# A change to a kernel

A Trainium2 kernel in Tile. Each change is traced through the code before it is run; then its result is given, and at the end why.

## The inputs

From the reference program:

~~~python
D_MODEL = 1024
BATCH = 1
SEQ = 2048
DEPTH = 2
DEC_BATCH = 8
DEC_SEQ = 4
PAST_LEN = 4096
PAGE_SIZE = 128
N_A_LAYERS = DEPTH // 2
N_B_LAYERS = DEPTH - N_A_LAYERS
EXPAND = 2
BRANCH_WIDTH = EXPAND * D_MODEL
A_HEADS = 4
A_KEY_WIDTH = D_MODEL // 2
A_HEAD_DK = A_KEY_WIDTH // A_HEADS
A_HEAD_DV = BRANCH_WIDTH // A_HEADS
A_GATE_RANK = 16
A_GATE_NORMALIZER = 16.0
A_CHUNK = 64
A_IN_WIDTH = 2 * A_KEY_WIDTH + 2 * BRANCH_WIDTH + A_GATE_RANK
B_HEAD_DIM = 64
B_HEADS = BRANCH_WIDTH // B_HEAD_DIM
B_KV_HEADS = 4
B_GROUP = B_HEADS // B_KV_HEADS
B_KV_WIDTH = B_KV_HEADS * B_HEAD_DIM
B_IN_WIDTH = 2 * BRANCH_WIDTH
WINDOW = 128
SWA_BLOCK = 128
ROPE_THETA = 10000.0
RMS_EPS = 1e-6
kernel_name = 'yoco_gla_swa_sink_decoder_step'
_drawn_inputs = setup_inputs
def setup_inputs(seed: int = 0) -> dict:
    key = jax.random.key(seed)
    ks = jax.random.split(key, 24)
    def nrm(k, shape, scale):
        return jax.random.normal(k, shape, jnp.float32) * scale
    win_buf = min(WINDOW, PAST_LEN)
    return {
        'x_prompt': nrm(ks[0], (BATCH, SEQ, D_MODEL), 1.0),
        'x_sample': nrm(ks[1], (DEC_BATCH, DEC_SEQ, D_MODEL), 1.0),
        'state_gla': nrm(ks[2], (N_A_LAYERS, DEC_BATCH, A_HEADS, A_HEAD_DK, A_HEAD_DV), 0.5),
        'cache_swa_k': nrm(ks[3], (DEC_BATCH, win_buf, B_KV_HEADS, B_HEAD_DIM), 1.0),
        'cache_swa_v': nrm(ks[4], (DEC_BATCH, win_buf, B_KV_HEADS, B_HEAD_DIM), 1.0),
        'a_norm': 1.0 + nrm(ks[5], (N_A_LAYERS, D_MODEL), 0.02),
        'a_w_in': nrm(ks[6], (N_A_LAYERS, D_MODEL, A_IN_WIDTH), D_MODEL ** -0.5),
        'a_w_gate2': nrm(ks[7], (N_A_LAYERS, A_GATE_RANK, A_KEY_WIDTH), A_GATE_RANK ** -0.5),
        'a_b_gate': nrm(ks[8], (N_A_LAYERS, A_KEY_WIDTH), 0.1),
        'a_out_norm': 1.0 + nrm(ks[9], (N_A_LAYERS, A_HEAD_DV), 0.02),
        'a_w_out': nrm(ks[10], (N_A_LAYERS, BRANCH_WIDTH, D_MODEL), BRANCH_WIDTH ** -0.5),
        'kv_norm': 1.0 + nrm(ks[11], (D_MODEL,), 0.02),
        'w_k': nrm(ks[12], (D_MODEL, B_KV_WIDTH), D_MODEL ** -0.5),
        'w_v': nrm(ks[13], (D_MODEL, B_KV_WIDTH), D_MODEL ** -0.5),
        'k_norm': 1.0 + nrm(ks[14], (B_HEAD_DIM,), 0.02),
        'b_norm': 1.0 + nrm(ks[15], (N_B_LAYERS, D_MODEL), 0.02),
        'b_w_in': nrm(ks[16], (N_B_LAYERS, D_MODEL, B_IN_WIDTH), D_MODEL ** -0.5),
        'b_q_norm': 1.0 + nrm(ks[17], (N_B_LAYERS, B_HEAD_DIM), 0.02),
        'b_sinks': nrm(ks[18], (N_B_LAYERS, B_HEADS), 0.5),
        'b_w_out': nrm(ks[19], (N_B_LAYERS, BRANCH_WIDTH, D_MODEL), BRANCH_WIDTH ** -0.5),
    }
def setup_inputs(seed=0):
    import zlib
    import numpy as np
    out = dict(_drawn_inputs(seed))
    spreads = {}
    factors = {'a_out_norm': 5.524,
     'kv_norm': 2.755,
     'k_norm': 2.936,
     'b_norm': 8.0,
     'b_q_norm': 8.0,
     'b_sinks': 58.857}
    for name, (base, spread) in spreads.items():
        noise = np.random.default_rng([zlib.crc32(name.encode()), seed]).standard_normal(out[name].shape)
        drawn = base * np.exp(spread * noise) if base else spread * noise
        out[name] = __import__('jax').numpy.asarray(drawn.astype(out[name].dtype))
    for name, factor in factors.items():
        out[name] = (out[name] * factor).astype(out[name].dtype)
    return out
~~~

## The kernel

This version passes the check below. Parts that the changes do not touch are left out, as marked.

~~~python
from contextlib import ExitStack
import numpy as np
import concourse.bass as bass
import concourse.tile as tile
from concourse import mybir
from concourse.masks import make_identity
F32 = mybir.dt.float32
F16 = mybir.dt.float16
BF16 = mybir.dt.bfloat16
U8 = mybir.dt.uint8
AF = mybir.ActivationFunctionType
ALU = mybir.AluOpType
# ... lines 13 to 15 left out
P = 128
D = 1024
SEQ = 2048
NCH = SEQ // P
NBL = 4
KT = D // P
# ... lines 22 to 24 left out
NKV = 4
GRP = 8
NS, TS = 8, 4
SMP = NS * TS
# ... lines 29 to 37 left out
SST = 1.0
SOG = 16.0
OSC = 1.0 / (SOG * SW)
SWB = 256.0
OSCB = 1.0 / (4.0 * SWB)
OA = SQ * SST
VB = 8.0
PB = 1024.0
NW = 12
NG = 2
SMC = 3
# ... lines 49 to 55 stand in the diff
    nc = tc.nc
    ctx = ExitStack()
    with ctx:
        cp = ctx.enter_context(tc.tile_pool(name="cp", bufs=1))
        sb = ctx.enter_context(tc.tile_pool(name="sb", bufs=2))
        ps = ctx.enter_context(tc.tile_pool(name="ps", bufs=1, space=PSUM))
        dr = ctx.enter_context(tc.tile_pool(name="dr", bufs=1, space=DRAM))
        _body(tc, nc, cp, sb, ps, dr, i, o)
def _body(tc, nc, cp, sb, ps, dr, i, o):
    uniq = [0]
    def nm(s):
        uniq[0] += 1
        return f"{s}_{uniq[0]}"
    def T(tag, shape, dt, bufs=None):
        return sb.tile(shape, dt, tag=tag, name=nm(tag), **({} if bufs is None else {"bufs": bufs}))
    def PT(tag, shape, dt=F32, bufs=1):
        return ps.tile(shape, dt, tag=tag, name=nm(tag), bufs=bufs)
# ... lines 73 to 105 left out
    def gain(t, src, load):
        load(t, src.rearrange("(k p) -> p k", p=P))
# ... lines 108 to 113 left out
    rtd = dr.tile([P, NCH, 4, HD], F32, tag="rtd", name="rtd")
    ogd = [dr.tile([P, 2, BW], F16, tag=f"ogd{c}", name=f"ogd{c}") for c in range(NCH)]
    ogd2 = [dr.tile([P, 2, 2, D], F16, tag=f"oge{c}", name=f"oge{c}") for c in range(NCH)]
    wfd = [dr.tile([P, 8, 2, 512], F16, tag=f"wf{n}", name=f"wf{n}") for n in range(7)]
    ud = [dr.tile([P, 2, D], F16, tag=f"ud{c}", name=f"ud{c}") for c in range(NCH - 4, NCH)]
    hd = [dr.tile([P, D], F32, tag=f"hd{c}", name=f"hd{c}") for c in range(NCH)]
    def weave(main, fill):
        main, fill = list(main), list(fill)
        done = 0
        for n, f in enumerate(main):
            f()
            upto = len(fill) * (n + 1) // len(main)
            for g in fill[done:upto]:
                g()
            done = upto
        for g in fill[done:]:
            g()
    def run(steps):
        for f in steps:
            f()
    def mix(a, b):
        out = []
        weave([lambda f=f: out.append(f) for f in a], [lambda f=f: out.append(f) for f in b])
        return out
    def behind(steps, n):
        def one(f):
            with tc.high_priority(offset=-n):
                f()
        return [lambda f=f: one(f) for f in steps]
# ... lines 143 to 156 left out
    class Unit:
        def __init__(self, parts, ncol, gs, kts, groups=0):
            self.ncol, self.t, self.pre, self.groups = ncol, None, None, groups
            self.parts, self.gs, self.kts = parts, gs, list(kts)
        def steps(self):
            if self.pre is not None:
                return [self.fetch]
            return [lambda half=half: self.load(half) for half in range(2)]
        def convert(self, half, dst):
            ncol, gs = self.ncol, self.gs
            nk = 512 // ncol
            raw = T("wraw", [P, 512], F32, 3)
            for n, (off, w, src) in enumerate(self.parts):
# ... lines 170 to 185 left out
        def load(self, half):
            if self.t is None:
                self.t = T("W", [P, 2, 1024], F16, NW)
            self.convert(half, lambda hl: self.t[:, hl, half * 512 : half * 512 + 512])
        def prepare(self):
            uniq[0] += 1
            self.pre = dr.tile([P, 2, 1024], F16, tag=f"pre{uniq[0]}", name=f"pre{uniq[0]}")
            def one(half):
# ... lines 194 to 197 left out
        def fetch(self):
            self.t = T("W", [P, 2, 1024], F16, NW)
            nc.sync.dma_start(self.t, self.pre)
        def __call__(self, k, hl, s):
            return self.t.rearrange("p z (k c) -> p z k c", c=self.ncol)[:, hl, k, s]
    ALL = slice(0, None)
    class Cols:
# ... lines 205 to 210 left out
        def steps(self):
            return [f for u in self.units for f in u.steps()]
        def prepare(self):
            return [f for u in self.units for f in u.prepare()]
        def __call__(self, kt, hl, s=ALL):
            return self.units[kt // self.per](kt % self.per, hl, s)
        def cols(self, n):
            return [lambda kt, hl, x=x: self(kt, hl, slice(x * P, (x + 1) * P)) for x in range(n)]
    PASSES = ((0, 0), (0, 1), (1, 0))
    def proj_steps(out, lhs, rhs, nk, per=4):
        todo = [(k, n, a, b) for k in range(nk) for n, (a, b) in enumerate(PASSES)]
        box = []
        def step(part):
            if not box:
                box.append(out())
            for k, n, a, b in part:
                mm(box[0], lhs(k, a), rhs(k, b), start=k == 0 and n == 0, stop=k == nk - 1 and n == 2)
        return [lambda part=todo[x : x + per]: step(part) for x in range(0, len(todo), per)], box
# ... lines 229 to 240 left out
        for half in range(2):
# ... lines 242 to 247 left out
        for hl in range(2):
# ... lines 249 to 252 left out
    uT = [T("uT", [P, KT, 2, 512], F16, 4) for _ in range(NBL)]
# ... lines 254 to 326 left out
    class Blk:
# ... lines 328 to 330 left out
        def qk_steps(self):
            out = []
            for w, at in ((self.w.q, "q"), (self.w.k, "k")):
                st, box = proj_steps(lambda: PT("pj", [P, 512], bufs=2), w, lambda k, b: uT[self.j][:, k, b, :], KT)
# ... lines 335 to 361 left out
        def vg_steps(self, c, which_=(0, 1)):
            out = []
            for which in which_:
                w = (self.w.v, self.w.g)[which]
                st, box = proj_steps(lambda: PT("pj", [P, 512], bufs=2), lambda k, a: uT[self.j][:, k, a, c * P : (c + 1) * P], w, KT)
# ... lines 367 to 378 left out
        def level_steps(self):
            def diag():
                S = self.S = T("S", [P, 512], F32, 1)
                Sv = S.rearrange("p (c t) -> p c t", t=P)
                E = T("E", [P, 512], F32, 2)
                dve.tensor_tensor(E, self.q, self.k, ALU.mult)
                X = T("X", [P, 2, 512], F16, 2)
# ... lines 386 to 391 left out
            def level(li, m):
                bt, S, qT, kT = self.bt, self.S, self.q, self.k
                NB = 256 // m
                btv = bt.rearrange("p (B z m) -> p B z m", z=2, m=m)
                ref = btv[:, :, 0, m - 1 : m].to_broadcast([P, NB, m])
                E = T("E", [P, 512], F32, 2)
                Ev = E.rearrange("p (B z m) -> p B z m", z=2, m=m)
                if m > 1:
                    pool.tensor_tensor(Ev[:, :, 0, :], ref, btv[:, :, 0, :], ALU.subtract)
                    dve.tensor_tensor(Ev[:, :, 1, :], btv[:, :, 1, :], ref, ALU.subtract)
                    act(E, E, AF.Exp, scale=1.0 / 16)
                    dve.tensor_tensor(Ev[:, :, 0, :], Ev[:, :, 0, :], kT.rearrange("p (B z m) -> p B z m", z=2, m=m)[:, :, 0, :], ALU.mult)
                    dve.tensor_tensor(Ev[:, :, 1, :], Ev[:, :, 1, :], qT.rearrange("p (B z m) -> p B z m", z=2, m=m)[:, :, 1, :], ALU.mult)
                else:
# ... lines 406 to 408 left out
                    dve.tensor_tensor(e1, e1, qT.rearrange("p (B z) -> p B z", z=2)[:, :, 1], ALU.mult)
                    act(Ev[:, :, 0, 0], kT.rearrange("p (B z) -> p B z", z=2)[:, :, 0], AF.Copy)
                X = T("X", [P, 2, 512], F16, 2)
                split((X[:, 0], X[:, 1]), E)
                pl = PT("lev", [P, 512])
                for c in range(4):
                    for n, (a, b) in enumerate(PASSES):
                        mm(
                            pl[:, c * 64 : (c + 1) * 64].rearrange("p (B m) -> p B m", m=m),
                            X[:, a, c * P : (c + 1) * P],
                            X[:, b, c * P : (c + 1) * P].rearrange("p (B z m) -> p B z m", z=2, m=m)[:, :, 1, :],
# ... lines 420 to 422 left out
                dve.copy_predicated(
                    S.rearrange("p (B z m) -> p B z m", z=2, m=m)[:, :, 1, :],
                    lvm[:, li, :].rearrange("p (B m) -> p B m", m=m),
# ... lines 426 to 428 left out
        def decay_steps(self):
            def qe_():
                E0 = T("E", [P, 512], F32, 2)
                act(E0, self.bt, AF.Exp, scale=1.0 / 16)
# ... lines 433 to 435 left out
                qe = self.qe = T("qe", [P, 2, 512], F16, NG)
                split((qe[:, 0], qe[:, 1]), E0)
            def ke_():
                E1 = T("E", [P, 512], F32, 2)
                bc = self.bt.rearrange("p (c t) -> p c t", t=P)
# ... lines 441 to 443 left out
                kx = T("X", [P, 2, 512], F16, 2)
                split((kx[:, 0], kx[:, 1]), E1)
                ke = self.ke = T("ke", [P, 2, 512], F16, NG)
                nc.sync.dma_start(ke.rearrange("p a (c d) -> p (a c) d", d=P), kx.rearrange("p a x -> p (a x)"), transpose=True)
            def sh_():
                Sh = self.Sh = T("Sh", [P, 2, 512], F16, NG)
                split((Sh[:, 0], Sh[:, 1]), self.S, SST / (SQ * SQ))
            return behind([qe_, ke_, sh_], 300)
        def chunk_steps(self, c):
            s = slice(c * P, (c + 1) * P)
            h, j = self.h, self.j
            first = j == 0 and c == 0
            last = j == NBL - 1 and c == 3
            box = {}
            def kv():
                v = self.v[c]
                pkv = PT("kv", [P, 512])
                for n, (a, b) in enumerate(PASSES):
                    mm(pkv, self.ke[:, a, s], v[:, b], start=n == 0, stop=n == 2)
                sn = T("st", [P, 512], F32, 2)
                box["old"] = state[0]
                if first:
# ... lines 466 to 468 left out
                box["sn"] = sn
            def out():
                v = self.v[c]
                po = box["po"] = PT("o", [P, 512], bufs=2)
                for n, (a, b) in enumerate(PASSES):
                    mm(po, self.Sh[:, a, s], v[:, b], start=n == 0, stop=first and n == 2)
                if not first:
                    sh = box["old"][1]
                    for n, (a, b) in enumerate(PASSES):
                        mm(po, self.qe[:, a, s], sh[:, b], start=False, stop=n == 2)
            def upd():
                sn = box["sn"]
                if last:
                    fin = T("E", [P, 512], F32, 2)
# ... lines 483 to 488 left out
            def norm():
                po = box["po"]
                og = box["og"] = T("og", [P, 512], F32, 1)
                ss = T("ss", [P, 3], F32, 4)
                act(og, po, AF.Square, accum_out=ss[:, 0:1])
                k2 = (2.0 / (DESC * SOG)) ** 2
                r = rsqrt(ss[:, 0:1], P, k2 / DV, k2 * EPS * OA * OA * DK)
                dve.scalar_tensor_tensor(og, po, r[:, 0:1], self.sg[c], ALU.mult, ALU.mult)
            return behind([kv, out, upd, norm], -20) + [lambda: spill_og(box["og"], ogd[j * 4 + c], h, pool)]
    state = [None]
    def spill_og(og, dst, h, eng):
        ot = T("ogT", [P, 2, 512], F16, 2)
        split((ot[:, 0], ot[:, 1]), og, eng=eng)
        nc.sync.dma_start(dst[:, :, h * 512 : (h + 1) * 512], ot)
    def spill_halves(og, c, g):
# ... lines 504 to 516 stand in the diff
                wide = lambda: mm(out, w(k, 0), a_[:, kts[k]], start=k == 0, stop=k == nk - 1)
                if k == 0:
                    wide()
                mm(out[:, 0, :], w(k, 1), a_[:, kts[k], 0, :], start=False, stop=False)
                if k > 0:
                    wide()
        def total(dst, x0, x1, scale):
            for a in range(x0, x1, 1):
                if a == x0 or a % 8 == 0:
                    b = min(x1, a // 8 * 8 + 8)
                    src = box[a // 8][:, a % 8 : b - a // 8 * 8]
                    d = dst[:, a - x0 : b - x0]
                    act(d, src[:, :, 1], AF.Copy, scale=scale)
                    dve.scalar_tensor_tensor(d, src[:, :, 0], scale, d, ALU.mult, ALU.add)
        return [lambda x=x, w=w: one(x, w) for x, w in enumerate(tiles)], total
# ... lines 532 to 535 left out
    ogTs = [None]
    class SampleA:
        def __init__(self, h, w):
            self.h, self.w = h, w
        def proj_steps(self):
            w = self.w
            st, total = sproj_steps([w.q, w.k] + w.v.cols(4) + w.g.cols(4), KT, lambda: uTs)
            def fin():
                self.qkv = T("sqk", [P, 6, SMP], F32, 1)
                total(self.qkv, 0, 6, DESC * SQ)
                self.sg = T("ssg", [P, 4, SMP], F32, 1)
                total(self.sg, 6, 10, 1.0)
                silu2(self.sg)
            if self.h == 0:
                st.append(lambda: glow(uTs, SMP, gls))
            return st + [fin]
        def steps(self):
# ... lines 553 to 560 left out
            def diag():
                if h == 0:
                    ogTs[0] = T("ogTs", [P, 16, 2, SMP], F16, 1)
                bx["bt"] = T("sbt", [P, SMP], F32, 1)
                logs(gls, h, SMP, rms, bx["bt"])
                qs, ks = self.qkv[:, 0, :], self.qkv[:, 1, :]
                S = bx["S"] = T("S", [96, SMP], F32, 1)
                X0 = dup3(T("ssm", [P, 2, 3, SMP], F16, 1), ks)
                X1 = dup3(T("sq2", [P, 2, 3, SMP], F16, 1), qs)
                pd = PT("lev", [P, 512])
                for n, (a, b) in enumerate(PASSES):
                    mm(pd[:96, :SMP], f(X0, a), X1[:, b, 0, :], start=n == 0, stop=n == 2)
                dve.tensor_tensor(S, pd[:96, :SMP], id3, ALU.mult)
            def level(li, m):
                bt, S = bx["bt"], bx["S"]
                qs, ks = self.qkv[:, 0, :], self.qkv[:, 1, :]
                vw = lambda t: vw_(t, m)
                btv = vw(bt)
                ref = btv[:, :, 0, m - 1 : m].to_broadcast([P, SMP // 2 // m, m])
                E = T("k1", [P, SMP], F32, 2)
                Ev = vw(E)
                dve.tensor_tensor(Ev[:, :, 0, :], ref, btv[:, :, 0, :], ALU.subtract)
                dve.tensor_tensor(Ev[:, :, 1, :], btv[:, :, 1, :], ref, ALU.subtract)
                act(E, E, AF.Exp, scale=1.0 / 16)
                dve.tensor_tensor(Ev[:, :, 0, :], Ev[:, :, 0, :], vw(ks)[:, :, 0, :], ALU.mult)
                dve.tensor_tensor(Ev[:, :, 1, :], Ev[:, :, 1, :], vw(qs)[:, :, 1, :], ALU.mult)
                X = dup3(T("ssm", [P, 2, 3, SMP], F16, 1), E)
                pl = PT("lev", [P, 512])
                pv = pl[:96, :16].rearrange("p (B m) -> p B m", m=m)
                for n, (a, b) in enumerate(PASSES):
                    mm(pv, f(X, a), vw(X[:, b, 0, :])[:, :, 1, :], start=n == 0, stop=n == 2)
                dve.copy_predicated(vw(S)[:, :, 1, :], lvs[:, li, :].rearrange("p (B m) -> p B m", m=m), pv)
            def mid():
                bt, S = bx["bt"], bx["S"]
                qs, ks = self.qkv[:, 0, :], self.qkv[:, 1, :]
                Sh = bx["Sh"] = T("Sh", [96, SMP], F16, NG)
                act(Sh, S, AF.Copy, scale=SST / (SQ * SQ))
                dve.scalar_tensor_tensor(Sh[32:64], S[32:64], SST / (SQ * SQ), Sh[32:64], ALU.mult, ALU.subtract)
                E0 = T("k1", [P, SMP], F32, 2)
                act(E0, bt, AF.Exp, scale=1.0 / 16)
# ... lines 601 to 603 left out
                qe = T("k2", [P, 2, SMP], F16, 2)
                split((qe[:, 0], qe[:, 1]), E0)
                qm = bx["qm"] = T("qe", [P, 2, NS, SMP], F16, NG)
                for a in range(2):
                    dve.tensor_tensor(qm[:, a], qe[:, a].unsqueeze(1).to_broadcast([P, NS, SMP]), bmq, ALU.mult)
            def stack():
                bt = bx["bt"]
                ks = self.qkv[:, 1, :]
                E1 = T("k1", [P, SMP], F32, 2)
                E3 = T("sq1", [P, 3, SMP], F32, 1)
                dve.tensor_tensor(b3(E1), b3(bt)[:, :, TS - 1 : TS].to_broadcast([P, NS, TS]), b3(bt), ALU.subtract)
                act(E1, E1, AF.Exp, scale=1.0 / 16)
                s3 = [P, 3, SMP]
                dve.tensor_tensor(E3, E1.unsqueeze(1).to_broadcast(s3), ks.unsqueeze(1).to_broadcast(s3), ALU.mult)
                vd = T("pst", [P, 4, 3, SMP], F32, 2)
                act(vd, self.qkv[:, 2:].unsqueeze(2).to_broadcast([P, 4, 3, SMP]), AF.Copy)
                pk = PT("tr", [96, P], bufs=2)
                pv_ = PT("tr", [96, 512], bufs=2)
# ... lines 622 to 628 left out
                vst = bx["vst"] = T("ke", [96, 512], F16, NG)
# ... lines 630 to 656 left out
            def fin():
# ... lines 658 to 667 left out
                sg = self.sg
# ... lines 669 to 673 left out
    class KV(Cols):
        def __init__(self):
            self.per = 2
            kv = NKV * HD
# ... lines 678 to 680 left out
    class GroupW:
# ... lines 682 to 685 left out
        def steps(self):
            return [f for w in self.kv + [self.q, self.g] for f in w.steps()]
# ... lines 688 to 691 left out
    UP = [4 * (m // 2) + m % 2 for m in range(8)]
    def form_steps(m):
        b, f = {}, {}
        def load():
            for n, (r, z) in enumerate(((0, 0), (0, 1), (1, 0), (1, 1))):
                t = T(("wraw", "wraw", "qT", "kT")[n], [P, 512], F32, 3 if n < 2 else 1)
                k = UP[m] + 2 * r
                nc.sync.dma_start(t, i["b_w_out"][0][k * P : (k + 1) * P, z * 512 : z * 512 + 512])
                b[r, z] = t
            f[0], f[3], f[5] = b[0, 0], b[1, 0], b[1, 1]
# ... lines 702 to 720 left out
    def some(n=2):
# ... lines 722 to 740 left out
    first = u_steps(0)
# ... lines 742 to 752 left out
    lvm = T("lvm", [P, 7, 256], U8, 1)
# ... lines 754 to 766 left out
    weave([f for c in range(4) for f in cur.vg_steps(c, (0,))] + cur.vg_steps(0, (1,)), cur.level_steps() + cur.decay_steps())
# ... lines 768 to 770 left out
    for n, (h, j) in enumerate(blocks):
        nxt = None
        if n + 1 < len(blocks):
            h2, j2 = blocks[n + 1]
            nxt = Blk(h2, j2, hw[h2])
# ... lines 776 to 785 left out
        if last:
            samp = SampleA(h, cur.w)
            for f in samp.proj_steps():
                f()
        if nxt:
            for f in nxt.qk_steps():
                f()
        if late:
            weave(cur.vg_steps(0, (1,)), [])
        if last:
            ch = [cur.chunk_steps(c) for c in range(3)]
            weave([f for c in range(1, 4) for f in cur.vg_steps(c, (0,))], ch[0] + lv[:3] + ch[1][:3] + lv[3:5] + ch[2][:3])
            run(hw[h + 1].v.steps() if h + 1 < AH else wo.steps()[4:])
            for c in range(1, 4):
                weave(cur.vg_steps(c, (1,)), (ch[c - 1][3:] if c > 1 else []) + lv[3 + c * 2 : 5 + c * 2])
            for f in ch[2][3:]:
                f()
            run(hw[h + 1].g.steps() if h + 1 < AH else wo1.steps()[8:])
        else:
            for c in range(3):
                if n == len(blocks) - 2:
                    if c == 0:
                        wo_aside()
                    more = (wo1.steps()[:8] + wo.steps()[:4])[c * 4 : c * 4 + 4]
                else:
                    more = side[c * 2 : c * 2 + 2] if n < 2 else some(PR[j])
                weave(cur.vg_steps(c + 1, (0, 1) if n else (1,)), mix(cur.chunk_steps(c) + lv[(0,3,6)[c]:(3,6,8)[c]], sparts[(0,3,7)[c]:(3,7,99)[c]]) + more)
                if j == NBL - 2 and h + 1 < AH and c == 0:
                    hw[h + 1] = head_weights(h + 1)
                    for u in hw[h + 1].qk:
                        for f in u.steps():
                            f()
            sparts = []
        if n == 0:
# ... lines 820 to 863 left out
            psk = PT("tr", [P, NKV], bufs=2)
# ... lines 865 to 867 left out
        prev_tail = cur.chunk_steps(3) + (nxt.decay_steps() if nxt else [])
        if j == NBL - 1:
            sparts = samp.steps()
            prev_tail += sparts[:4]
            del sparts[:4]
            if nxt is None:
                prev_tail += sparts
        cur = nxt
    def a_out(c):
        ot, hs = [], []
        def load():
            for q in range(4):
                ot.append(box_o["first"][:, q] if c == 0 else T(("sg", "v")[c % 2], [P, 8, P], F16, 4))
                nc.sync.dma_start(ot[q], ogd[c][:, q % 2, q // 2 * D : q // 2 * D + D], transpose=True)
        def fin(half, pp):
            cs = slice(half * 512, half * 512 + 512)
            xr = T("X", [P, 512], F32, 2)
            nc.sync.dma_start(xr, i["x_prompt"][0, c * P : (c + 1) * P, cs])
            h = T(("E", "st")[half], [P, 512], F32, 2)
            dve.scalar_tensor_tensor(h, pp, OSC, xr, ALU.mult, ALU.add)
            nc.sync.dma_start(hd[c][:, cs], h)
            hs.append(h)
            if half == 0:
                return
            cc = c % 4
            if c >= NCH - 4:
                norm_T(hs, P, lambda hl: ud[cc][:, hl], flat=True)
                return
            if cc == 0:
                uT[c // 4] = T("uT", [P, KT, 2, 512], F16, 4)
            u = uT[c // 4]
# ... lines 899 to 909 stand in the diff
            pt = PT("tr", [SMP, 512], bufs=2)
            for x in range(4):
                tp(pt[:, x * P : (x + 1) * P], t[:, x, :], idf)
            finish_s(half, pt)
        return st + [fin]
    def a_finish_s(half, pt):
        cs = slice(half * 512, half * 512 + 512)
        xr = T("X", [SMP, 512], F32, 2)
        nc.sync.dma_start(xr, xs_in[:, cs])
        h = T("st", [SMP, 512], F32, 2)
        dve.tensor_tensor(h, pt, xr, ALU.add)
        nc.sync.dma_start(hsd[:, cs], h)
        if half == 1:
            h0 = T("E", [SMP, 512], F32, 2)
            nc.sync.dma_start(h0, hsd[:, :512])
            norm_T((h0, h), SMP, lambda hl: uTs[:, :, hl, :])
    aout = [a_out(c) for c in range(NCH)]
    tail = NCH - 2
# ... lines 928 to 934 left out
    weave(prev_tail, todo)
    tags += ["qe", "ke", "Sh"]
    for c in range(lead, tail):
        aout[c + 1][0]()
        weave(aout[c][1][0] + aout[c][1][1], some(each))
        if c == 7:
            for half, w in enumerate((wo, wo1)):
                run(out_sample(w.cols(4), half, a_finish_s))
    def rope_mul(eng, t1, t2, src, ct, st):
# ... lines 944 to 947 left out
        eng.tensor_tensor(t2[:, :, :H2], src[:, :, H2:], st[:, :H2].unsqueeze(1).to_broadcast(hs), ALU.mult)
        eng.tensor_tensor(t2[:, :, H2:], src[:, :, :H2], st[:, H2:].unsqueeze(1).to_broadcast(hs), ALU.mult)
# ... lines 950 to 952 left out
    Kd = [dr.tile([P, NKV, 2, P], F16, tag=f"Kd{c}", name=f"Kd{c}") for c in range(NCH)]
    Vd = [dr.tile([P, NKV, 2, HD], F16, tag=f"Vd{c}", name=f"Vd{c}") for c in range(NCH)]
    skvd = dr.tile([P, NKV, SMP], F32, tag="skvd", name="skvd")
    KK = T("lvm", [P, NKV, 2, P], F16, 1)
    Kring = T("gl", [P, 2, 5, P], F16, 1)
    pool.memset(KK[:, :, 1, HD:], 0.0)
    class BBlk:
# ... lines 960 to 962 left out
        def steps(self):
            g, c, w = self.g, self.c, self.w
            u = uT[c // 4]
            ts = slice((c % 4) * P, (c % 4 + 1) * P)
            lhs = lambda k, a: u[:, k, a, ts]
            qst, qb = proj_steps(lambda: PT("pj", [P, 512], bufs=2), lhs, w.q, KT, 2)
            if g == 0:
                kst, kb = proj_steps(lambda: PT("tr", [P, 512], bufs=2), lhs, kvw, KT, 2)
            else:
                kst, kb = [], []
            gst, gb = proj_steps(lambda: PT("tr" if g else "pj", [P, 512], bufs=2), lhs, w.g, KT, 2)
            def q_norm():
                ss = T("ss9", [P, 8], F32, 2)
                sq = T("E", [P, 512], F32, 2)
                act(sq, qb[0], AF.Square)
                dve.tensor_reduce(ss, h3(sq), AX.X, ALU.add)
                r = rsqrt(ss, P, 1.0 / HD, EPS / DESC / DESC, 8)
                qn = T("qT", [P, 512], F32, 1)
                dve.tensor_tensor(h3(qn), h3(qb[0]), r.unsqueeze(2).to_broadcast([P, 8, HD]), ALU.mult)
                q1 = self.q1 = T("kT", [P, 512], F32, 1)
                q2 = T("S", [P, 512], F32, 1)
                rope_mul(pool, h3(q1), h3(q2), h3(qn), self.rt[:, 0, :], self.rt[:, 1, :])
                pool.tensor_tensor(q1, q1, q2, ALU.add)
            def k_load():
                n = 4 if g == 0 else 2
                self.rt = T("bt", [P, 4, HD], F32, 2)
                nc.sync.dma_start(self.rt[:, :n], rtd[:, c, :n])
            def k_norm():
# ... lines 991 to 994 left out
                jk = T("E", [P, 512], F32, 2)
                act(f3(jk[:, : NKV * HD]), pk, AF.Square)
                dve.tensor_reduce(ssk[:, :NKV], f3(jk[:, : NKV * HD]), AX.X, ALU.add)
# ... lines 998 to 1001 left out
                k3 = T("E", [P, 512], F32, 2)
                kn, t1 = f3(k3[:, : NKV * HD]), f3(k3[:, NKV * HD :])
                dve.tensor_tensor(kn, pk, r[:, :NKV].unsqueeze(2).to_broadcast([P, NKV, HD]), ALU.mult)
                t2 = f3(T("S", [P, 512], F32, 1)[:, : NKV * HD])
                rope_mul(pool, t1, t2, kn, self.rt[:, 2, :], self.rt[:, 3, :])
                pool.tensor_tensor(t1, t1, t2, ALU.add)
                if c == NCH - 1:
                    nc.sync.dma_start(o["ckp"][0], t1)
                    vf = T("E", [P, 512], F32, 2)[:, : NKV * HD]
# ... lines 1011 to 1015 left out
            def k_fetch():
                V = Vt[(g * NCH + c) % NV]
# ... lines 1018 to 1022 left out
            def gate():
                sg = self.sg = T("sg", [P, 512], F32, 4)
# ... lines 1025 to 1043 left out
        def attend_steps(self):
            g = self.g
            bx = {}
            def scores(hp):
                nk = len(self.Vs)
# ... lines 1049 to 1098 left out
            def first():
                weights()
                values(0)
            def last():
                values(1)
                og = T("wraw", [P, 512], F32, 3)
# ... lines 1105 to 1107 left out
    class SampleB:
        def __init__(self, g, w):
            self.g, self.w = g, w
        def proj_steps(self):
            w = self.w
            first = [x for v in w.kv for x in v.cols(NKV)]
            st, total = sproj_steps(w.q.cols(4) + w.g.cols(4) + first, KT, lambda: uTs)
            def fin():
                if first:
                    t = T("sq1", [P, NKV, SMP], F32, 1)
                    total(t, 8, 12, 1.0)
                    nc.sync.dma_start(skvd, t)
                self.qk = T("sqk", [P, 5, SMP], F32, 1)
                nc.sync.dma_start(self.qk[:, 0, :], skvd[:, self.g])
                total(self.qk[:, 1:], 0, 4, 1.0)
                self.sg = T("ssg", [P, 4, SMP], F32, 1)
                total(self.sg, 4, 8, 1.0)
                silu2(self.sg)
            return st + [fin]
        def steps(self):
# ... lines 1128 to 1131 left out
            def norm():
# ... lines 1133 to 1140 left out
                kv = bx["kv"] = T("skv", [N, P], F32, 1)
# ... lines 1142 to 1144 left out
            def square():
                kv, qr = bx["kv"], bx["qr"]
# ... lines 1147 to 1155 left out
            def norm_k():
                kv, rk = bx["kv"], bx["rk"]
# ... lines 1158 to 1169 left out
            def norm_q():
                qr = bx["qr"]
                dve.tensor_tensor(h3(qr), h3(qr), bx["r"][:N].unsqueeze(2).to_broadcast([N, 8, HD]), ALU.mult)
                q1 = bx["q1"] = T("Sh", [N, 512], F32, NG)
# ... lines 1174 to 1176 left out
            def split_q():
                q1 = bx["q1"]
                Qh = bx["Qh"] = T("ke", [N, GRP, 2, HD], F16, NG)
                act(Qh[:, :, 0, :], h3(q1), AF.Copy)
                dve.tensor_copy(Qh[:, :, 1, :], Qh[:, :, 0, :])
                QL = bx["QLs"] = T("Sh", [N, GRP, HD], F16, NG)
                pool.tensor_tensor(QL, h3(q1), Qh[:, :, 0, :], ALU.subtract)
            def norm_2():
                Qh, KK = bx["Qh"], bx["KK"]
                pK = PT("tr", [P, N], F16, bufs=2)
# ... lines 1187 to 1189 left out
                pQ = PT("tr", [P, GRP, N], F16, bufs=2)
# ... lines 1191 to 1194 left out
            def norm_3():
                QL = bx["QLs"]
                pL = PT("tr", [HD, GRP, N], F16, bufs=2)
# ... lines 1198 to 1202 left out
            def cache():
                kc = T("st", [P, NS, HD], F32, 2)
                nc.sync.dma_start(kc, i["cache_swa_k"][:, :, g, :].rearrange("b j d -> j b d"))
                vc = T("st", [P, NS, HD], F32, 2)
                nc.sync.dma_start(vc, i["cache_swa_v"][:, :, g, :].rearrange("b j d -> j b d"))
                KC = bx["KC"] = T("ke", [P, NS, 2, HD], F16, NG)
                split((KC[:, :, 0], KC[:, :, 1]), kc, eng=pool)
                VC = bx["VC"] = T("ke", [P, NS, 2, HD], F16, NG)
                act(vc, vc, AF.Copy, scale=VB)
                split((VC[:, :, 0], VC[:, :, 1]), vc, eng=pool)
            def cache_2():
                KC = bx["KC"]
                pKc = PT("tr", [P, NS, P], F16, bufs=2)
                for b in range(NS):
                    tp(pKc[:, b, :], KC[:, b].rearrange("p a d -> p (a d)"), idh)
                Kc = bx["Kc"] = T("Sh", [P, NS, P], F16, NG)
                act(Kc, pKc, AF.Copy)
            def att(tq):
# ... lines 1221 to 1223 left out
                pS = PT("o", [P, 160], bufs=2)
# ... lines 1225 to 1229 left out
                bs = slice(tq * 4, tq * 4 + 4)
                mm(pS[:, P:], f2(Q1[:, bs]), Kn, start=True, stop=False)
                mm(pS[:, P:], f2(Q2[:, bs]), Kn, start=False, stop=True)
                sm = bx["sm"] = T("ssm", [P, 160], F32, 1)
                mx = T("mxs", [P, 4], F32, 2)
                sk = sinkr[:, g : g + 1]
                dve.tensor_tensor_reduce(sm, pS, smask[:, tq, :], 1.0, sk, ALU.add, ALU.max, mx[:, 0:1])
                dve.tensor_scalar(mx[:, 1:2], mx[:, 0:1], -0.125, None, ALU.mult)
                act(sm, sm, AF.Exp, scale=0.125, bias=mx[:, 1:2], accum_out=mx[:, 2:3])
# ... lines 1239 to 1241 left out
                dve.tensor_scalar(sm, sm, mx[:, 2:3], None, ALU.mult)
            def att_2(tq):
                sm = bx["sm"]
                pP = PT("tr", [P, 2, P], bufs=2)
                tp(pP[:, 0, :], sm[:, :P], idf)
                tp(pP[:SMP, 1, :], sm[:, P:], idf)
# ... lines 1248 to 1250 left out
                Pc = T("ogT", [P, 2, 2, 4, GRP, TS], F16, 2)
# ... lines 1252 to 1256 left out
            def att_3(tq):
                Pc, VC, Vn = bx["Pc"], bx["VC"], bx["Vn"]
                pO = PT("kv", [P, GRP // 2, 4, TS])
                for b4 in range(4):
                    b = tq * 4 + b4
                    for pr in range(2):
                        out = pO[pr * HD : (pr + 1) * HD, :, b4, :]
                        rr = lambda t: t.rearrange("p (x z) t -> p z x t", z=2)[:, pr]
# ... lines 1265 to 1269 left out
                tk = slice(tq * 16, tq * 16 + 16)
                dve.scalar_tensor_tensor(of, pO.rearrange("p x b t -> p x (b t)"), 2.0**-22, self.sg[:, :, tk], ALU.mult, ALU.mult)
                split((smo[0][:, g * 4 : g * 4 + 4, 0, tk], smo[0][:, g * 4 : g * 4 + 4, 1, tk]), of)
            return [norm, square, norm_k, norm_q, split_q, norm_2, norm_3, cache, cache_2] + [lambda tq=tq, f=f: f(tq) for tq in range(2) for f in (att, att_2, att_3)]
    aout[NCH - 1][0]()
    weave(aout[tail][1][0] + aout[tail + 1][1][0], some(99))
    run(gw[0].kv[0].steps() + gw[0].q.steps())
    weave(aout[tail][1][1] + aout[tail + 1][1][1], [])
    run(gw[0].g.steps())
    uT[NBL - 1] = T("uT", [P, KT, 2, 512], F16, 4)
    for c in range(4):
        for hl in range(2):
            nc.sync.dma_start(uT[NBL - 1][:, :, hl, c * P : (c + 1) * P], ud[c][:, hl], transpose=True)
    pin[0] = True
# ... lines 1284 to 1306 stand in the diff
        turn[kind] += 1
        return T(tag, shape, dt, BUFS.get(tag, 2))
    class Pair:
# ... lines 1310 to 1333 stand in the diff
                whole(2, z)
                dve.tensor_tensor(a[3, z], a[3, z], a[2, z], ALU.add)
                put(2, z, a[3, z])
            def two(z):
                whole(0, z)
                dve.tensor_tensor(a[2, z], a[0, z], a[2, z], ALU.subtract)
                dve.tensor_tensor(a[0, z], a[3, z], a[0, z], ALU.subtract)
                put(3, z, a[0, z])
            def three(z):
                put(4, z, a[2, z])
            def four(z):
# ... lines 1345 to 1350 stand in the diff
            dve.scalar_tensor_tensor(d, pp, OSCB, t, ALU.mult, ALU.add)
            return d
        def y(self, c, half, pp, t):
            cs = slice(half * 512, half * 512 + 512)
            hr = T("E", [P, 512], F32, 2)
            nc.sync.dma_start(hr, hd[c][:, cs])
            dve.tensor_tensor(hr, hr, t, ALU.add)
            nc.sync.dma_start(o["y"][0, c * P : (c + 1) * P, cs], self.add("st", pp, hr))
        def steps(self, n):
            tag, w = PRODS[n]
            c0, c1 = 2 * self.p, 2 * self.p + 1
            todo = [(k, a, b) for k in range(8) for a, b in PASSES]
            box = []
            def step(part):
                if not box:
                    box.append(PT(tag, [P, 512], bufs=2))
                for x in part:
                    k, a, b = todo[x]
                    mm(box[0], self.l[n][a][:, k, :], wf[w](k, b), start=x == 0, stop=x == 23)
# ... lines 1370 to 1376 stand in the diff
                elif n == 2:
                    self.p5 = pp
                elif n == 3:
                    self.u2 = self.add("lvm", pp, self.s1)
                    self.v = self.add("E", self.p5, self.u2)
                elif n == 4:
                    self.u3 = self.add("kT", pp, self.u2)
                    self.y(c1, 1, pp, self.v)
                elif n == 5:
                    self.y(c0, 1, pp, self.v)
                else:
                    self.y(c1, 0, pp, self.u3)
            return [lambda x=x: step(range(x, x + 4)) for x in range(0, 24, 4)] + [fin]
    def b_finish_s(half, pt):
        cs = slice(half * 512, half * 512 + 512)
        hr = T("E", [SMP, 512], F32, 2)
        nc.sync.dma_start(hr, hsd[:, cs])
        y = T("st", [SMP, 512], F32, 2)
        dve.tensor_tensor(y, pt, hr, ALU.add)
        nc.sync.dma_start(o["ys"].flatten_outer_dims()[:, cs], y)
    blks = []
    parts = {}
# ... lines 1399 to 1404 stand in the diff
        if n < NKV * NCH:
            g, c = divmod(n, NCH)
            blk = BBlk(g, c, gw[g], blks[-1] if c else None)
            blks.append(blk)
            fill = blk.steps()
            parts[n] = blk.attend_steps()
            if c == (SMC if g + 1 < NKV else 0):
# ... lines 1412 to 1419 stand in the diff
        }
        nf = ORDER.count("f")
        seen = done = 0
        for x in ORDER:
            if x == "f":
                seen += 1
# ... lines 1426 to 1456 stand in the diff
        later(o[od][:, : WIN - TS], i[ca][:, TS:])
    pin[0] = False
# ... lines 1459 to 1477 stand in the diff
    for n, m in enumerate(LEVELS):
        for t in range(64):
            lv[:, n, t] = (s // (2 * m) == t // m) & (s % (2 * m) < m)
    half = HD // 2
    inv = (np.float64(10000.0) ** (-(np.arange(half, dtype=np.float32) / np.float32(half)).astype(np.float64))).astype(np.float32)
    def tables(pos):
        ang = (pos.astype(np.float32)[:, None] * inv[None, :]).astype(np.float32)
        c, s = np.cos(ang), np.sin(ang)
        return np.stack([np.concatenate([c, c], 1), np.concatenate([-s, s], 1)]).astype(np.float32)
    rope = tables(np.arange(SEQ)).reshape(2, NCH, P, HD).transpose(0, 2, 1, 3)
    t = np.arange(P)[:, None]
# ... lines 1489 to 1530 left out
def kernel(**inputs):
# ... lines 1532 to 1546 left out
    return tuple(r.results[0][f"out_{name}_dram"] for name, _ in _OUTS)
~~~

## The check

Each version is built for the chip and then run in the instruction-level simulator with its race detector on. The run must end, and the outputs must be finite and agree with the reference within bounds. A version can fail by a data race, a semaphore race, a deadlock, NaN or inf, wrong values, a read of memory that it has not written, or a refusal by the build. The simulator fills memory that was never written with NaN and refuses most reads of bytes that still belong to an earlier tile. Tile gives a tile its slot at its first write; tiles of one tag take their slots in the order in which the code first writes them, while other ready work may be reordered; a deadlock over slots is found when the kernel is built. The race detector takes semaphore waits and drains, with what follows from them, as order. Queue order serves between TensorE's matmuls and transposes, except in the row-tile case below; on another engine it does not order a compute instruction's write after an earlier compute instruction's read, whatever the distance. It also counts as data races, when nothing orders them, two engines on one PSUM bank and 32-partition quadrant, reads included; two matmuls from different row tiles of one tiling mode into one bank and quadrant; and two Pool instructions in which different Q7 cores both read or both write the same 16 partitions, the cores being counted from each operand's start partition. A wait on an engine's compute instruction covers its earlier compute instructions. Most reads of SBUF or PSUM bytes last written under another tensor's name are refused, padding included.

## Change 1, to the kernel above

~~~diff
--- before.py
+++ after.py
@@ -49,7 +49,7 @@
 NV = 5
 KL = 5
 QL = 9
-PR = (2, 4, 2, 0)
+PR = (1, 4, 2, 0)
 class Ctx:
     pass
 def build(tc, i, o):
@@ -504,13 +504,13 @@
         ot = T("ogT", [P, 2, 512], F16, 2)
         split((ot[:, 0], ot[:, 1]), og, eng=pool)
         nc.sync.dma_start(ogd2[c].rearrange("p a k x -> p (a k) x")[:, :, g * 256 : (g + 1) * 256], ot.rearrange("p a (k x) -> p (a k) x", k=2))
-    def sproj_steps(tiles, nk, act_hi_lo, kts=None):
+    def sproj_steps(tiles, nk, act_hi_lo, kts=None, bank=("pj", 2)):
         box = []
         kts = kts or list(range(nk))
         def one(x, w):
             if x % 8 == 0:
                 n = min(8, len(tiles) - x)
-                box.append(PT("pj", [P, 512], bufs=2)[:, : n * 2 * SMP].rearrange("p (x z t) -> p x z t", z=2, t=SMP))
+                box.append(PT(bank[0], [P, 512], bufs=bank[1])[:, : n * 2 * SMP].rearrange("p (x z t) -> p x z t", z=2, t=SMP))
             out = box[x // 8][:, x % 8]
             a_ = act_hi_lo()
             for k in range(nk):
@@ -899,11 +899,11 @@
             norm_T(hs, P, lambda hl: u[:, :, hl, cc * P : (cc + 1) * P])
         out = []
         for half, w in enumerate((wo, wo1)):
-            st, box = proj_steps(lambda: PT("pj", [P, 512], bufs=2), lambda k, a: ot[k // 8 * 2 + a][:, k % 8, :], w, 16)
+            st, box = proj_steps(lambda half=half: PT(("pj", "o")[half], [P, 512], bufs=2), lambda k, a: ot[k // 8 * 2 + a][:, k % 8, :], w, 16)
             out.append(st + [lambda half=half, box=box: fin(half, box[0])])
         return load, out
     def out_sample(tiles, half, finish_s, kts=None, sc=OSC):
-        st, total = sproj_steps(tiles, len(kts or range(16)), lambda: ogTs[0], kts)
+        st, total = sproj_steps(tiles, len(kts or range(16)), lambda: ogTs[0], kts, (("kv", "lev")[half], 1))
         def fin():
             t = T("ssg", [P, 4, SMP], F32, 1)
             total(t, 0, 4, sc)
@@ -1284,23 +1284,21 @@
     ORDER = "AffffffffBfAfffffffAfffAfBffff"
     PRODS = (("pj", 0), ("pj", 3), ("o", 2), ("tr", 1), ("tr", 4), ("o", 5), ("pj", 6))
     wf = {}
-    def wform_big(n, parts=1):
-        t = T("uT", [P, 8, 2, 512], F16, 4)
-        for x in range(parts):
-            ks = slice(x * 8 // parts, (x + 1) * 8 // parts)
-            nc.sync.dma_start(t[:, ks], wfd[n][:, ks])
-        wf[n] = lambda k, hl, s=ALL: t[:, k, hl, s]
-    def wform(n):
-        ts = []
-        for x in range(4):
-            t = T("W", [P, 2, 2, 512], F16, NW)
-            nc.sync.dma_start(t, wfd[n][:, 2 * x : 2 * x + 2])
-            ts.append(t)
-        wf[n] = lambda k, hl, s=ALL: ts[k // 2][:, k % 2, hl, s]
+    def wform_big(n, x, box={}):
+        if x == 0:
+            t = box[n] = T("uT", [P, 8, 2, 512], F16, 4)
+            wf[n] = lambda k, hl, s=ALL: t[:, k, hl, s]
+        ks = slice(2 * x, 2 * x + 2)
+        nc.sync.dma_start(box[n][:, ks], wfd[n][:, ks])
+    def wform(n, x, ts={}):
+        t = ts[n, x] = T("W", [P, 2, 2, 512], F16, NW)
+        nc.sync.dma_start(t, wfd[n][:, 2 * x : 2 * x + 2])
+        wf[n] = lambda k, hl, s=ALL: ts[n, k // 2][:, k % 2, hl, s]
+    quarters = lambda f, n: [lambda x=x: f(n, x) for x in range(4)]
     BUFS = {"v": 4, "sg": 4, "wraw": 3, "qT": 1, "kT": 1, "S": 1, "og": 1, "lvm": 1}
     RAW = ("v", "sg") * 4 + ("sth", "pst") * 2
     FORM = ("X", "ogT", "X", "ogT", "qe", "ke", "qe", "ke")
-    TEMP = ("wraw", "Sh", "wraw", "Sh", "wraw", "bt", "bt", "og")
+    TEMP = ("wraw", "bt", "wraw", "bt", "wraw", "og", "qT", "S")
     turn = {"raw": 0, "form": 0, "temp": 0}
     def ring(kind, tags_, shape, dt):
         tag = tags_[turn[kind] % len(tags_)]
@@ -1310,24 +1308,31 @@
         def __init__(self, p):
             self.p, self.r, self.l = p, {}, {}
         def load(self, x):
-            first = (("og", "lvm"), ("qT", "kT"), ("bt", "bt"), ("S", "sg"))[x]
+            first = (("og", "lvm"), ("qT", "kT"), ("bt", "bt"), ("S", "qe"))[x]
             ts = [T(tag, [P, 8, P], F16, BUFS.get(tag, 2)) if self.p == 0 else ring("raw", RAW, [P, 8, P], F16) for tag in first]
+            self.fetch(x, ts)
+            self.r[x] = ts
+            if x != 2:
+                self.l.setdefault({0: 0, 1: 1, 3: 6}[x], ts)
+        def fetch(self, x, ts):
             for hl in range(2):
                 nc.sync.dma_start(ts[hl], ogd2[2 * self.p + x // 2][:, hl, x % 2], transpose=True)
-            self.r[x] = ts
-            if x != 2:
-                self.l[{0: 0, 1: 1, 3: 6}[x]] = ts
         def sums(self):
             v2 = lambda t: t.rearrange("p k t -> p (k t)")
             a = {}
             def whole(x, z):
-                t = ring("temp", TEMP, [P, 512], F32)
+                if self.p == 0:
+                    tag = ("E", "wraw", "wraw", "wraw")[x]
+                    t = T(tag, [P, 512], F32, BUFS.get(tag, 2))
+                else:
+                    t = ring("temp", TEMP, [P, 512], F32)
                 hi, lo = (v2(q)[:, z * 512 : z * 512 + 512] for q in self.r[x])
                 dve.tensor_tensor(t, hi, lo, ALU.add)
                 a[x, z] = t
             def put(n, z, t):
                 if z == 0:
-                    self.l[n] = [ring("form", FORM, [P, 8, P], F16) for _ in range(2)]
+                    own = {2: ("ke", "ke"), 3: ("qe", "X"), 4: ("X", "ogT"), 5: ("ogT", "sg")}[n]
+                    self.l[n] = [T(tag, [P, 8, P], F16, BUFS.get(tag, 2)) if self.p == 0 else ring("form", FORM, [P, 8, P], F16) for tag in own]
                 split([v2(q)[:, z * 512 : z * 512 + 512] for q in self.l[n]], t)
             def one(z):
                 whole(3, z)
@@ -1345,6 +1350,8 @@
                 whole(1, z)
                 dve.tensor_tensor(a[1, z], a[1, z], a[0, z], ALU.subtract)
                 put(5, z, a[1, z])
+            if self.p == 0:
+                return [lambda f=f, z=z: f(z) for z in range(2) for f in (one, two, three, four)]
             return [lambda f=f, z=z: f(z) for f in (one, two, three, four) for z in range(2)]
         def add(self, tag, pp, t):
             d = T(tag, [P, 512], F32, BUFS.get(tag, 2))
@@ -1370,7 +1377,7 @@
             def fin():
                 pp = box[0]
                 if n == 0:
-                    self.s1 = T("st", [P, 512], F32, 2)
+                    self.s1 = T("Sh", [P, 512], F32, 2)
                     act(self.s1, pp, AF.Copy, scale=OSCB)
                 elif n == 1:
                     self.y(c0, 0, pp, self.s1)
@@ -1399,6 +1406,12 @@
     boundary = []
     pairs = [Pair(p_) for p_ in range(NCH // 2)]
     TOT = NKV * NCH
+    trickle, summing = [], []
+    def s_out(half):
+        cols = [slice(z * P, (z + 1) * P) for z in range(4)]
+        right = [k + 2 for k in UP]
+        fs, kts = ((0, 2, 5), UP + UP + right) if half else ((0, 3), UP + right)
+        return out_sample([lambda k, hl, z=z: wf[fs[k // 8]](k % 8, hl, z) for z in cols], half, b_finish_s, kts, OSCB)
     for t in range(-3, NKV * NCH):
         fill = []
         n = t + 3
@@ -1412,8 +1425,7 @@
                 sm = SampleB(g, gw[g])
                 boundary += [lambda sm=sm: run(sm.proj_steps())] + sm.steps()
         elif n < NKV * NCH + 3:
-            x = 2 * (n - TOT)
-            fill = pairs[0].steps(x) + pairs[0].steps(x + 1)
+            fill = (pairs[0].steps(0) + pairs[0].steps(1), pairs[1].steps(0) + pairs[1].steps(1), s_out(0) + pairs[0].steps(2))[n - TOT]
         lists = {
             "A": list(parts[t + 1][0]) if t + 1 in parts else [],
             "B": list(parts.pop(t)[1]) if t in parts else [],
@@ -1426,31 +1438,32 @@
                 upto = len(fill) * seen // nf
                 run(fill[done:upto])
                 done = upto
+                if trickle and seen % 3 == 0:
+                    trickle.pop(0)()
+                if summing and seen % 6 == 3:
+                    summing.pop(0)()
             elif lists[x]:
                 lists[x].pop(0)()
         if n < NKV * NCH and c == 12:
             if g + 1 < NKV:
                 run(gw[g + 1].steps())
-        if n in (TOT - 8, TOT - 5, TOT - 3):
-            wform_big((0, 2, 1)[(TOT - 8, TOT - 5, TOT - 3).index(n)], 4)
+        if n == TOT - 8:
+            t_ = T("uT", [P, 8, 8, P], F16, 4)
+            for x in range(4):
+                pr = pairs[x // 2]
+                pr.l[x % 2] = [t_[:, 2 * x], t_[:, 2 * x + 1]]
+                pr.fetch(x % 2, pr.l[x % 2])
+        if n in (TOT - 6, TOT - 3):
+            run(quarters(wform_big, {TOT - 6: 0, TOT - 3: 2}[n]))
         if n == TOT - 4:
-            wform(3)
-        if n == TOT - 2:
-            pairs[0].load(0)
+            run(quarters(wform, 3))
         if n == TOT - 1:
-            for x in (1, 3, 2):
-                pairs[0].load(x)
+            trickle += [lambda x=x: pairs[0].load(x) for x in (3, 2, 0, 1)] + quarters(wform_big, 1)
         if n == TOT:
-            wform_big(4, 4)
-            run(pairs[0].sums())
+            trickle += quarters(wform, 4) + quarters(wform, 5)
+            summing += pairs[0].sums()
         if n == TOT + 1:
-            wform(5)
-            pairs[1].load(0)
-            pairs[1].load(1)
-        if n == TOT + 2:
-            wform(6)
-            pairs[1].load(3)
-            pairs[1].load(2)
+            trickle += quarters(wform_big, 6)
         if boundary:
             boundary.pop(0)()
     for n, (od, ca) in enumerate((("cks", "cache_swa_k"), ("cvs", "cache_swa_v"))):
@@ -1459,19 +1472,15 @@
     for n, od in enumerate(("cks", "cvs")):
         for b in range(NS):
             nc.sync.dma_start(o[od][b, WIN - TS :], kvS[b * TS : (b + 1) * TS, n])
+    run(trickle + summing)
     for p_ in range(NCH // 2):
         more = []
         if p_ + 1 < NCH // 2:
             nxt = pairs[p_ + 1]
-            if p_ > 0:
-                more += [lambda x=x, nxt=nxt: nxt.load(x) for x in (0, 1, 3, 2)]
-            more += nxt.sums()
-        weave([f for n in range(0 if p_ else 6, 7) for f in pairs[p_].steps(n)], more)
-        if p_ in (3, 5):
-            cols = [slice(z * P, (z + 1) * P) for z in range(4)]
-            right = [k + 2 for k in UP]
-            fs, kts = ((0, 3), UP + right) if p_ == 3 else ((0, 2, 5), UP + UP + right)
-            run(out_sample([lambda k, hl, z=z, fs=fs: wf[fs[k // 8]](k % 8, hl, z) for z in cols], p_ // 5, b_finish_s, kts, OSCB))
+            more = [lambda x=x, nxt=nxt: nxt.load(x) for x in (3, 2, 0, 1)] + nxt.sums()
+        weave([f for n in range((3, 2, 0)[min(p_, 2)], 7) for f in pairs[p_].steps(n)], more)
+        if p_ == 5:
+            run(s_out(1))
 def consts():
     lv = np.zeros((P, 7, 64), np.float32)
     s = np.arange(P)
~~~

### Trace

Step 1. Hunks in order.
- `PR` goes from (2,4,2,0) to (1,4,2,0): fewer `some(...)` fills at j=0.
- `sproj_steps` gains `bank`; the PSUM tile tag becomes a parameter.
- `a_out` half 1 uses tag "o" instead of "pj".
- `out_sample` passes `(("kv", "lev")[half], 1)`: half 0 in tag "kv", half 1 in "lev", one slot each.
- `wform_big` and `wform` load one quarter per call (tags "uT", "W"); `TEMP` is changed.
- `Pair.load`, `fetch`, `sums`: tags og, lvm, qT, kT, bt, S, qe, E, wraw, ke, X, ogT, sg for p=0; `setdefault` on `l`.
- `s1` moves from "st" to "Sh".
- `trickle`, `summing` and `s_out` are new; the last three fills change.
- The loads at TOT-8, TOT-6, TOT-4, TOT-3, TOT-1, TOT and TOT+1 are rearranged.
- The final loop starts pairs 0, 1 and 2 at products 3, 2 and 0, and runs `s_out(1)` at p_=5.

Step 2. Trickle counts. `ORDER` holds 8+1+7+3+1+4 = 24 "f", so nf = 24. `seen % 3 == 0` pops 8 per trip; `seen % 6 == 3` pops at seen 3, 9, 15 and 21, four per trip. TOT = 64 and the last n is 66. At n=63 eight items are queued (4 loads, 4 quarters of form 1), all gone in n=64. At n=64 eight quarters of forms 4 and 5 are queued, gone in n=65. At n=65 four quarters of form 6 are queued, gone in n=66. The 8 sums go four in n=65 and four in n=66. `run(trickle + summing)` then finds nothing left. The counts are consistent.

Step 3. Does tag "uT" with 4 slots run short? In g=3, `uT[c // 4]` is last read at n=51, 55, 59 and 63. First writes come at n=56 (`t_`), n=58 (form 0), n=61 (form 2) and n=64 (form 1), each after a slot's last reader. The fifth, form 6, is written in n=66. `t_` is last read by `pairs[1].steps(1)`, issued in n=65. A slot is free in each case.

Step 4. Is `l[2]` complete before `pairs[0].steps(2)`? For p=0 the order is z outer, so `one(1)` is the fifth sum, popped at n=66, seen=3. The fill at n=66 is `s_out(0) + pairs[0].steps(2)`: `out_sample` returns 4 steps plus `fin`, so 5+7 = 12 items, and `upto = 12 * seen // 24`. Item 5 is reached at seen=12. Both halves are written by then, and `wf[2]` was loaded at n=61.

Step 5. `s_out(0)` reads `wf[0]` and `wf[3]`, loaded at 58 and 60. Its moving operand is `ogTs[0]`, all 32 tokens, with kts = UP + right = 0,1,4,5,8,9,12,13 and 2,3,6,7,10,11,14,15. When does the sample work of group 3 end? `SampleB` queues one projection call plus `[norm ... cache_2]` (9) plus 6, i.e. 16 items. The queues are added at n = 3, 19, 35 and 48 (c == SMC = 3, or c == 0 for g=3), one pop per trip. Group 0 takes n=3..18, group 1 19..34, group 2 35..50, group 3 51..66. For g=3, att(0) is popped at 61, att_2(0) at 62, att_3(0) at 63, att(1) at 64, att_2(1) at 65 and att_3(1) at 66. That pop, `if boundary: boundary.pop(0)()`, stands after the `ORDER` loop, so att_3(1) is issued after the whole of `s_out(0)`.

Step 6. Slots met by that order. Near its end `att_3` does `dve.scalar_tensor_tensor(of, pO..., self.sg[:, :, tk], ...)`. `self.sg` is `T("ssg", [P, 4, SMP], F32, 1)`, written in the projection's `fin` at n=51, with att_3(1) as its last reader. `s_out(0)`'s `fin` does `t = T("ssg", [P, 4, SMP], F32, 1)` and `total(t, 0, 4, sc)`. With one slot, the first `act(d, src[:, :, 1], ...)` into `t` must wait for the release of group 3's `self.sg`, hence for att_3(1).

Step 7. Can att_3(1) be scheduled ahead of that `fin`? Other ready work may be reordered, so program order alone does not settle it. att_3(1) writes `pO = PT("kv", [P, GRP // 2, 4, TS])` with default bufs=1. The tile of `s_out(0)` is `PT(bank[0], ..., bufs=bank[1])` with bank ("kv", 1), first written at seen=2 of n=66, ahead of this `pO` in the code. Tiles of one tag are first written in code order, so `pO` comes second and needs the release of the `s_out(0)` tile. That tile's readers are the `act` and `scalar_tensor_tensor` inside `total`, which write `t`.

Step 8. The chain closes. `total` needs the "ssg" slot; the slot needs att_3(1)'s read of `self.sg`; that read is in an instruction that also reads `pO`; `pO` needs the only "kv" slot; that slot needs `total`. Both tags have one buffer and neither side has a second way out. In the old code `out_sample` ran at p_=3 and p_=5, after all boundary items, and in tag "pj".

Step 9. A second consequence of the same order. att_3(1) writes `smo[0][:, 12:16, :, 16:32]`, while `s_out(0)` multiplies `ogTs[0]` over those tiles and tokens beforehand. The binding of `smo` to `ogTs` is left out. If they are one tile, the `ys` columns of half 0 would come from stale or unwritten data. This would show only in a run, after the build has placed the slots.

Step 10. Remaining places. `s1` in "Sh": `pairs[0].steps(0)` runs in n=64, and the "Sh" users of group 3's samples include `Kc` (read by att), with 2 slots. Pair 0's s1 is read by `y` and by `s1 + p` at product 3, in the final loop; pair 1's s1 is taken at n=65. `Kc`'s likely last reader is att(1), issued at n=64. The att lines are partly left out, but no added wait is visible.
`put` for pair 0 takes tag "ke" at n=65 (`one(0)`), two tiles. `VC` sits in "ke" until att_3(1), and `KC` is freed after cache_2. The second "ke" tile of `put(2)` thus needs `VC`'s slot, so `pairs[0].steps(2)` also waits on att_3(1). That alone could clear if att_3(1) could be scheduled ahead of `pairs[0].steps(2)`, but here it hangs on the same blocked instructions.
`s_out(1)` in "lev" at p_=5 comes after all sample work and finds its slots free.

Step 11. Forecast. The cycle over the single "ssg" and "kv" slots follows from printed lines and holds on every schedule. It would be found when the kernel is built, before the early read of step 9 could give wrong or unwritten values. A deadlock is expected.

Verdict before the run: it deadlocks (chance of passing: 3 in 100).

### Result

The version deadlocked.

~~~text
DeadlockException: Deadlock detected!
Tile ke_5143_30977 (needed by I-30979, InstTensorTensor from kernel.py::153) is waiting for a slot of tag 'ke' of pool 'sb' (bufs=2); all of that tag's slots are held by ke_4948_29819, ke_5142_30976.
Tile kv_5188_31331 (needed by I-31332, InstMatmult from kernel.py::82) is waiting for a slot of tag 'kv' of pool 'ps' (bufs=1); all of that tag's slots are held by kv_5181_31184.
Tile ssg_5190_31363 (needed by I-31364, InstActivation from kernel.py::529) is waiting for a slot of tag 'ssg' of pool 'sb' (bufs=1); all of that tag's slots are held by ssg_4652_28113.
Tile ogT_5180_31178 (needed by I-31181, InstMemset from kernel.py::1254) is waiting for a slot of tag 'ogT' of pool 'sb' (bufs=2); all of that tag's slots are held by ogT_5161_31072, ogT_5173_31156.
Tile sth_5238_31711 (needed by I-31713, InstDmaTransposeAnt from kernel.py::1319) is waiting for a slot of tag 'sth' of pool 'sb' (bufs=2); all of that tag's slots are held by sth_5154_31052, sth_5167_31113.
Tile pst_5239_31712 (needed by I-31714, InstDmaTransposeAnt from kernel.py::1319) is waiting for a slot of tag 'pst' of pool 'sb' (bufs=2); all of that tag's slots are held by pst_5155_31054, pst_5168_31115.
Tile sg_5211_31565 (needed by I-31567, InstDmaTransposeAnt from kernel.py::1319) is waiting for a slot of tag 'sg' of pool 'sb' (bufs=4); all of that tag's slots are held by sg_5093_30673, sg_5174_31157, sg_5202_31524, sg_5208_31548.
Tile v_5245_31756 (needed by I-31758, InstDmaTransposeAnt from kernel.py::1319) is waiting for a slot of tag 'v' of pool 'sb' (bufs=4); all of that tag's slots are held by v_5201_31523, v_5207_31547, v_5210_31564, v_5243_31740.
Tile pj_5275_31911 (needed by I-31912, InstMatmult from kernel.py::82) is waiting for a slot of tag 'pj' of pool 'ps' (bufs=2); all of that tag's slots are held by pj_5230_31653, pj_5268_31866.
If the tiles on a line above must be live at the same time, raise bufs= for their tag or give some of them another tag.
[cut]
~~~

## Trying a fix

Steps 6 to 8 found this: `ssg_5190` waits on `ssg_4652`, and `kv_5181` holds the only "kv" slot. `ke_5143` and `ogT_5180` (`Pc`) wait on pair 0's forms too, so `boundary` must empty at `n == TOT`, before the sums and `s_out(0)`; that also orders step 9's read.

~~~diff
--- before.py
+++ after.py
@@ -1465,5 +1465,5 @@
         if n == TOT + 1:
             trickle += quarters(wform_big, 6)
-        if boundary:
+        for _ in range(len(boundary) if n == TOT else min(1, len(boundary))):
             boundary.pop(0)()
     for n, (od, ca) in enumerate((("cks", "cache_swa_k"), ("cvs", "cache_swa_v"))):
~~~

The last three items, att(1), att_2(1) and att_3(1), now all come at the end of n=64. `VC`, `Pc`, `pO` and group 3's `self.sg` then precede pair 0's forms and the tiles of `s_out(0)`, and `smo[0]` is complete before the product. The risk is a second fault: block 63's spill also takes `ogT` behind two forms of pair 0, and left-out lines hide other users of the reused tags. A pass is more likely than not. Chance of passing: 66 in 100.

The patched version passed the check.

The run confirms that finishing group 3's samples at `n == TOT` clears the deadlock; it was not run on a chip. The patch cures the fault and gives up only the spread of two items. `ke_5143` does not wait on other forms: it is pair 0's own form 2, behind `ke_4948`. "must empty at `n == TOT`" is too strong: by the order of the printed lines an earlier trip would serve as well. Step 9's read and block 63's spill rest on left-out lines.

## Why change 1 failed

Tile gives a slot at the first write, in code order within a tag, and frees it after the last reader. The build deadlocks when the work that holds all slots of a tag cannot finish before another tile is released, and the last reader of that tile itself waits, directly or through further tiles, for a slot of the held tag. Before the change, `out_sample` ran at `p_ in (3, 5)`, after every boundary item, and products 2 and 3 of pair 0, which then had the "ogT" forms, ran as fill at n=65.

On a chip. The build stops while the instructions are being ordered, so no program exists and nothing reaches a chip.

The trace in hindsight. The forecast was right, by the real cause. Steps 5, 6 and 8 decided it. Step 1 is false in "the last three fills change": the fill at n=64 is `pairs[0].steps(0) + pairs[0].steps(1)` before and after, and only the last two differ. Step 7 is false in "`pO` comes second": `kv_5188` is numbered before `ssg_5190`, while `att_3(1)` follows the whole loop, so another tile, likely the last block's, stands between; the cycle stands. Step 10 leaves out "ogT": `Pc` of `att_2(1)` queues behind pair 0's forms 4 and 5, so "That alone could clear" was not tested against it. Step 9 rests on the left-out binding of `smo`; the patched version issues `att_3(1)` at n=64, before `s_out(0)`, so that order fault is absent there. The `Kc` reader in step 10 was a guess.

To carry over. When work is moved ahead of a queue that drains one item per trip, compute the trip of the last queued item, and check every tag with few slots that the moved work shares with the items still queued, SBUF and PSUM together.
